# A change to a kernel

A Trainium2 kernel in raw Bass. Each change is traced through the code before it is run; then its result is given, and at the end why.

## The inputs

From the reference program:

~~~python
D_MODEL = 1024
BATCH = 1
SEQ = 256
DEPTH = 1
MIX_WIDTH = D_MODEL
HYENA_WIDTH = MIX_WIDTH // 2
HYENA_ORDER = 2
HYENA_GROUPS = 8
SHORT_CONV_WIDTH = 3
FILTER_EMB_DIM = 33
FILTER_BANDS = (FILTER_EMB_DIM - 1) // 2
FILTER_HIDDEN = 64
DECAY_TARGET = 1e-2
FAST_DECAY_PCT = 0.3
SLOW_DECAY_PCT = 1.5
ATTN_WIDTH = MIX_WIDTH - HYENA_WIDTH
ATTN_HEADS = 4
ATTN_HEAD_DIM = ATTN_WIDTH // (2 * ATTN_HEADS)
Q_BLOCK = 128
HYENA_COLS = (HYENA_ORDER + 1) * HYENA_WIDTH
IN_COLS = HYENA_COLS + 3 * ATTN_WIDTH
N_EXPERTS = 16
EC_CAPACITY_FACTOR = 2
EXPERT_FF = 2816
NORM_EPS = 1e-6
DEPTH_2 = 2
D_FF = 2816
PLE_DIM = 256
CONV_WIDTH = 3
CONV_CH = 512
S5_CH = 512
S5_GROUP = 16
S5_GROUPS = S5_CH // S5_GROUP
S5_STATE = 64
AB_IN = 3 * CONV_CH + S5_CH
N_HEADS = 8
HEAD_DIM = 128
N_KV_HEADS = 2
IDX_HEADS = 8
IDX_DIM = 64
TOPK_MAX = 256
C_SIZES = (N_HEADS * HEAD_DIM, N_KV_HEADS * HEAD_DIM, N_KV_HEADS * HEAD_DIM,
           IDX_HEADS * IDX_DIM, IDX_DIM, IDX_HEADS)
def setup_inputs(seed=0):
    out = dict(first_inputs(seed))
    for name, value in second_inputs(seed + 1).items():
        if name != "x":
            out[name + "_2"] = value
    return out
def setup_inputs(seed=0):
    import zlib
    import numpy as np
    out = dict(_drawn_inputs(seed))
    spreads = {}
    factors = {'filt_freq': 2.883,
     'hyena_norm_g': 3.883,
     'lambda_k1': 3.225,
     'lambda_k2': 2.883,
     'subln_g': 4.519,
     'ffn_norm_g': 4.702,
     'final_norm_g': 8.278,
     's5_lam_re_2': 64.0,
     's5_lam_im_2': 64.0,
     's5_log_dt_2': 64.0,
     's5_b_re_2': 64.0,
     's5_b_im_2': 64.0,
     's5_c_re_2': 64.0,
     's5_c_im_2': 64.0,
     's5_b_glu_2': 64.0,
     's5_w_glu_2': 2.764}
    for name, (base, spread) in spreads.items():
        noise = np.random.default_rng([zlib.crc32(name.encode()), seed]).standard_normal(out[name].shape)
        drawn = base * np.exp(spread * noise) if base else spread * noise
        out[name] = jnp.asarray(drawn.astype(out[name].dtype))
    for name, factor in factors.items():
        out[name] = (out[name] * factor).astype(out[name].dtype)
    return out
~~~

## The kernel

This version passes the check below. Parts that the changes do not touch are left out, as marked.

~~~python
import math
from contextlib import ExitStack
import numpy as np
import concourse.bass as bass
from concourse import mybir
F32 = mybir.dt.float32
F32R = mybir.dt.float32r
I32 = mybir.dt.int32
ALU = mybir.AluOpType
ACT = mybir.ActivationFunctionType
AX = mybir.AxisListType.X
P = 128
S = 256
ST = S // P
D = 1024
DK = D // P
EPS = 1e-6
# ... lines 18 to 23 left out
HEADS, DH = 4, 64
LAM_INIT = 0.8 - 0.6 * math.exp(0.0)
NE, CAP, FF = 16, 32, 2816
NG = 4
FG = FF // NG
# ... lines 29 to 35 left out
DOWN_UNITS = len(DOWN_TILES) * NG // DOWN_LOADS
# ... lines 37 to 42 left out
QH, HD, KVH, IH, ID = 8, 128, 2, 8, 64
TOPK = 64
C_IN = QH * HD + 2 * KVH * HD + IH * ID + ID + IH
SLOT = 3072
SLOTS = 8
WIDE_SLOT = 2 * FF
EXPERT_LOADS = DK + DOWN_LOADS
WIDE = 6
READY = 12
FIRST_WIDE = DK + 3
WIDE_USES = EXPERT_LOADS * NE
# ... lines 54 to 59 stand in the diff
NARROW = 5
S5_SLOTS = 6
S2 = S // 2
ARENA = 16256
NARROW_USES = FF // P + S5_SLOTS + 3
WORK = 12288
FIX = {}
_at = 0
for _n, _w in [("ident", P), ("ones", P), ("group_mean", P), ("mask_b", 2), ("seed1", P), ("seed2", P), ("slot_no", CAP),
# ... lines 69 to 76 left out
for _n, _w in [("ident", P), ("attn_g", DK), ("conv_w", 36), ("conv_b", 12), ("filt", 3), ("zT", S), ("w1", HID), ("w2", HID)]:
# ... lines 78 to 102 left out
class Ring:
    def __init__(self):
        self.marks = [0] * READY
        self.last = [-1] * READY
# ... lines 107 to 118 left out
    def landing(self, n, dmas=1):
        s = self.slot_of(n)
        self.marks[s] += 16 * dmas
        self.mark[n] = self.marks[s]
        self.freed[n] = self.last[s] + 1
        self.last[s] = n
        return self.mark[n]
# ... lines 126 to 146 left out
def setup(nc, stack):
    k = Core()
    k.nc = nc
    base = -(-nc.sbuf_base // 32) * 32
# ... lines 151 to 153 left out
    k.early = place("early", EARLY_AT, [P, WIDE_SLOT], F32)
# ... lines 155 to 172 left out
    k.ps = stack.enter_context(nc.psum_tensor("ps", [P, 8, 512], F32))
# ... lines 174 to 178 left out
    k.h_splits = k.w_splits = k.w_highs = 0
    made = {}
    def sem(name):
        if name not in made:
            made[name] = stack.enter_context(nc.semaphore(name))
        return made[name]
    k.sem = sem
    k.vector_order, k.pool_order = InOrder(sem("vector_order")), InOrder(sem("pool_order"))
    k.slot_ready = [k.sem(f"slot_ready{i}") for i in range(READY)]
    k.ready = lambda n: k.slot_ready[Ring.slot_of(n)]
    k.slot_freed = k.sem("slot_freed")
    k.use = Ring()
# ... lines 191 to 193 left out
    k.ident = fix(k, "ident")
# ... lines 195 to 204 left out
def wide_slot(k, n, first_one=False):
    if first_one and n in EARLY_LOADS:
        return k.early[:, 0:WIDE_SLOT]
    if first_one and n == ONCE_LOAD:
        return k.arena[:, HT0:HT0 + WIDE_SLOT]
    where, at = WIDE_AT[place_of(n if first_one else n + EXPERT_LOADS)]
    return {"ring": k.ring, "work": k.work}[where][:, at:at + WIDE_SLOT]
def area(core, at, width, /, **shape):
    return view(core.arena[:, R0 + at:R0 + at + width], **shape)
# ... lines 214 to 220 left out
def load_slots(k, sync, weights):
    for n, pairs in weights:
        if k.use.freed[n]:
            sync.wait_ge(k.slot_freed, k.use.freed[n])
        for dst, src in pairs:
            sync.dma_start(dst, src).then_inc(k.ready(n), 16)
# ... lines 227 to 233 left out
    step(vector.scalar_tensor_tensor(out=out, in0=n, scalar=-c1, in1=angle, op0=ALU.mult, op1=ALU.add))
    step(vector.scalar_tensor_tensor(out=out, in0=n, scalar=-c2, in1=out, op0=ALU.mult, op1=ALU.add))
    step(vector.scalar_tensor_tensor(out=out, in0=n, scalar=-c3, in1=out, op0=ALU.mult, op1=ALU.add))
# ... lines 237 to 251 left out
def prologue_buffers(k):
# ... lines 253 to 270 left out
    b.ident, b.attn_g, b.conv_w, b.conv_b, b.filt = (table(n) for n in ("ident", "attn_g", "conv_w", "conv_b", "filt"))
# ... lines 272 to 280 left out
    b.Y = work(k, 6144, 2048, m=FM)
# ... lines 282 to 285 left out
    three, four, five = (lambda at, w, n=n: k.ring[:, n * SLOT + at:n * SLOT + at + w] for n in (3, 4, 5))
# ... lines 287 to 294 left out
    b.sq = view(five(2048, 1024), n=2)
# ... lines 296 to 310 left out
def prologue(k, t, first_out):
    sem = k.sem
# ... lines 313 to 318 left out
    square_sum, root, normed, x_square = sem("ms_ready"), sem("ms_root"), sem("normed"), sem("x_square")
# ... lines 320 to 333 left out
    sq_put, ms_done, at_root, at_inverse = sem("sq_put"), sem("ms_done"), sem("at_root"), sem("at_inverse")
    k.h_splits, k.w_splits, k.w_highs = DK, W_IN_TILES, W_IN_TILES
# ... lines 336 to 349 left out
    scale = DH ** -0.5
# ... lines 351 to 360 left out
    def load(sync):
# ... lines 362 to 366 left out
        for n in range(1, DK - 2):
            sync.dma_start(slot(k, n), t["w_in_tiles"][n]).then_inc(k.ready(n), 16)
# ... lines 369 to 377 left out
        sync.dma_start(slot(k, DK - 1), t["w_in_tiles"][DK - 1]).then_inc(k.ready(DK - 1), 16)
        sync.wait_ge(convolved, 12)
        sync.dma_start(slot(k, DK - 2), t["w_in_tiles"][DK - 2]).then_inc(k.ready(DK - 2), 16)
    def tensor(pe):
# ... lines 382 to 477 left out
        def turn(h):
# ... lines 479 to 509 left out
        for bank in range(4):
# ... lines 511 to 563 left out
        for n in range(2):
            pe.wait_ge(sq_put, n + 1)
# ... lines 566 to 583 left out
        for n in range(first_out, first_out + 3):
            pe.wait_ge(k.ready(n), k.use.mark[n])
# ... lines 586 to 595 left out
    def scalar(act):
        def high(c):
            if c < 3:
                act.wait_ge(w_first_loaded[c], 16)
            elif c % 3 == 0:
                act.wait_ge(k.ready(c // 3), 16)
            act.activation(k.w_high[:, c % HIGHS], raw(c), ACT.Copy).then_inc(win_high, 1)
        def put(c):
# ... lines 604 to 607 left out
            else:
                act.activation(b.qk[:, c - 12, :], k.ps[:, c % 3, 0:S], ACT.Copy).then_inc(copied, 1)
        def put_values(i):
            act.wait_ge(column_done, COLUMNS + 1 + i)
            act.activation(b.v[:, i, :], k.ps[:, 6 + i, :], ACT.Copy).then_inc(copied, 1)
# ... lines 613 to 617 left out
        def sine(layer):
# ... lines 619 to 622 left out
            for ti in range(ST):
                arg = b.arg[ti * HID:(ti + 1) * HID, :]
                first = 1 if ti == 0 else 0
                for part in range(2):
                    act.activation(b.hid_pairs[0:HID, part, ti, :], arg, ACT.Sin)
                    last = act.activation(b.hid_pairs[HID:2 * HID, part, ti, first:], arg[:, first:], ACT.Sin,
                                          scale=1.0 if part == 0 else -1.0)
            last.then_inc(sin_done, 1)
        def put_z(o):
            for ti in range(ST):
                act.wait_ge(z_turned, ST * o + ti + 1)
                act.activation(b.zs[:, ti, :], k.ps[:, ti, :], ACT.Copy).then_inc(z_put, 1)
        def skipped(o, c):
            act.wait_ge(gated, HC * (o - 1) + c + 1) if o else act.wait_ge(convolved, 8 + c + 1)
            act.activation(b.zsk[:, c, :], z[:, c, :], ACT.Copy,
                           scale=fix(k, "skip")[:, 4 * o + c:4 * o + c + 1]).then_inc(skip_put, 1)
        def frequency(i):
            order, mm = i // (FM + 1), i % (FM + 1)
            if mm in (1, 3):
                act.wait_ge(freq_ready, i + 1)
                act.activation(b.K[:, order, mm, :], filter_bank(i), ACT.Copy).then_inc(freq_put, 1)
            if mm == FM:
                act.wait_ge(mixed_dve, 2 * order + 1)
                act.activation(b.Kn[:, order, :], b.K[:, order, 0, :], ACT.Copy).then_inc(freq_put, 1)
                act.wait_ge(freq_put, FREQ_PUTS * order + 3)
                act.activation(b.Kn[0:1, order, :], b.K[0:1, order, 1, :], ACT.Copy).then_inc(freq_put, 1)
# ... lines 649 to 652 left out
                act.activation(b.K[0:1, order, 3, :], filter_bank(i)[32:33, :], ACT.Copy).then_inc(freq_put, 1)
        def exponentials(h):
            act.wait_ge(score_put, h + 1)
            for n in range(4):
                act.activation(b.s[:, h % 2, n, :], b.s[:, h % 2, n, :], ACT.Exp, scale=-1.0,
                               bias=m[:, 8 + 4 * (h % 2) + n:9 + 4 * (h % 2) + n],
                               accum_out=m[:, 16 + 4 * (h % 2) + n:17 + 4 * (h % 2) + n]).then_inc(exp_done, 1)
        def turned(h):
            act.wait_ge(a_turned, h + 1)
            act.activation(b.aT[:, h % 2], k.ps[:, 6, :].rearrange("p (t s) -> p t s", t=ST), ACT.Copy).then_inc(aT_put, 1)
        def output(h):
            act.wait_ge(o_done, h + 1)
            act.activation(b.oT[:, h, :], k.ps[:, 7, 0:S], ACT.Copy).then_inc(o_put, 1)
        def square(c):
            act.wait_ge(gated, HC + c + 1)
            act.activation(b.tmp[:, c, :], z[:, c, :], ACT.Square).then_inc(hy_square, 1)
# ... lines 669 to 671 left out
        act.activation(b.xn[:, 0, :], k.x[:, 0, :], ACT.Square, accum_out=stat[:, 0:1]).then_inc(x_square, 1)
        act.wait_ge(square_sum, 1)
        act.activation(stat[:, 2:4], stat[:, 2:4], ACT.Sqrt).then_inc(root, 1)
        high(0)
        for i, kk in enumerate(KK_ORDER):
# ... lines 677 to 679 left out
            act.activation(k.hT_high[:, kk, :], x_bank(kk), ACT.Copy, scale=b.attn_g[:, kk:kk + 1]).then_inc(hT_high, 1)
# ... lines 681 to 719 left out
        for n in range(2):
            act.wait_ge(o_put, HEADS)
            act.activation(b.sq[:, n, :], b.oT[:, 2 * n:2 * n + 2, :], ACT.Square).then_inc(sq_put, 1)
# ... lines 723 to 725 left out
        act.activation(at_rms, k.ps[:, 6, 0:8], ACT.Sqrt, scale=1.0 / P, bias=eps).then_inc(at_root, 1)
# ... lines 727 to 729 left out
        act.activation(b.hy_m, k.ps[:, 5, 0:4 * HC], ACT.Sqrt, bias=eps).then_inc(at_root, 1)
    def vector(dve):
        step = k.vector_order.on(dve)
# ... lines 733 to 779 left out
        def real_part(o):
            dve.wait_ge(product_put, 8 * o + 8)
            dve.tensor_tensor(b.Y[:, 1, :], b.prods[1][:, 0, :], b.prods[1][:, 1, :], ALU.subtract).then_inc(mixed_dve, 1)
# ... lines 783 to 822 left out
        dve.tensor_scalar(stat[:, 2:4], stat[:, 0:2], 1.0 / D, EPS, ALU.mult, ALU.add).then_inc(square_sum, 1)
        layer_arg(0)
        dve.wait_ge(root, 1)
# ... lines 826 to 829 left out
        for i, kk in enumerate(KK_ORDER):
# ... lines 831 to 899 left out
    def gpsimd(pool):
        step = k.pool_order.on(pool)
# ... lines 902 to 905 left out
        for h in range(HEADS):
            pool.tensor_scalar(b.bias[:, h], b.dist, -slopes[h] / scale, None, ALU.mult).then_inc(bias_put, 1)
        for o in range(NORD):
# ... lines 909 to 912 left out
            pool.tensor_tensor(b.Y[:, 0, :], first[:, 0, :], first[:, 1, :], ALU.subtract).then_inc(mixed, 1)
            pool.wait_ge(product_put, 8 * o + 4)
            pool.tensor_tensor(b.Y[:, 2, :], first[:, 2, :], first[:, 3, :], ALU.add).then_inc(mixed, 1)
            pool.wait_ge(product_put, 8 * o + 6)
            pool.tensor_tensor(b.Y[:, 3, :], second[:, 2, :], second[:, 3, :], ALU.add).then_inc(mixed, 1)
    return load, Stage(tensor, scalar, vector, gpsimd)
def mixer_part(k, pe, first, t, chunks, done=None):
    for half in range(2):
        for kk in chunks:
# ... lines 922 to 927 left out
def mixer_out(k, first, mixT, seed=None, put=None):
    out_done = k.sem("out_done")
    def tensor(pe):
        for n in range(first, first + 3):
            pe.wait_ge(k.ready(n), k.use.mark[n])
# ... lines 933 to 943 left out
def routing(k, first_out):
    sem = k.sem
    out_done = sem("out_done")
    ms_ready, rt_root, r_ready, normed = sem("ms_ready"), sem("ms_root"), sem("rt_h_ready"), sem("normed")
# ... lines 948 to 1007 left out
    def tensor(pe):
# ... lines 1009 to 1011 left out
        for t in range(ST):
            pe.wait_ge(normed, 2 + t + 1)
            for half in range(2):
                for j in range(4):
                    kk = 4 * half + j
                    last = pe.transpose(k.ps[:, 4 + 2 * t + half, j * P:(j + 1) * P], k.x[:, t, kk * P:(kk + 1) * P], k.ident)
# ... lines 1018 to 1026 left out
        for t in range(ST):
            last = pe.transpose(k.ps[:, 1, t * NE:(t + 1) * NE], logitT[0:NE, t * P:(t + 1) * P], k.ident[0:NE, 0:NE])
        last.then_inc(aff_turned, 1)
        keep_busy(k, pe, 7, 5)
        pe.wait_ge(aff_ready, 3)
        for t in range(ST):
            last = pe.transpose(k.ps[0:NE, 2, t * P:(t + 1) * P], aff[:, t, :], k.ident)
        last.then_inc(aff_turned, 1)
        keep_busy(k, pe, 7, 12)
        pe.wait_ge(slots_ready, 1)
        for t in range(ST):
            last = pe.transpose(k.ps[:, 3, t * NE:(t + 1) * NE], count[0:NE, t * P:(t + 1) * P], k.ident[0:NE, 0:NE])
        last.then_inc(slots_turned, 1)
        keep_busy(k, pe, 7, 1)
    def scalar(act):
        def put_turned(t):
            for half in range(2):
                act.wait_ge(hT_bank, 4 + 2 * t + half + 1)
                act.activation(k.hT[:, 4 * half:4 * half + 4, t * P:(t + 1) * P],
                               k.ps[:, 4 + 2 * t + half, :].rearrange("p (k s) -> p k s", k=4), ACT.Copy).then_inc(xT_put, 1)
        def scaled(t):
            act.activation(h[:, t, :], k.x[:, t, :], ACT.Copy, scale=m[:, 4 + t:5 + t]).then_inc(r_ready, 1)
            act.activation(h_parts[0][:, t, :], k.x[:, t, :], ACT.Copy, scale=m[:, 4 + t:5 + t]).then_inc(h_high, 1)
        put_turned(0)
        act.wait_ge(ms_ready, 2)
        act.activation(m[:, 2:4], m[:, 2:4], ACT.Sqrt).then_inc(rt_root, 1)
# ... lines 1053 to 1056 left out
        for t in range(ST):
            act.activation(aff[:, t, :], logit[:, t, :], ACT.Exp, bias=m[:, 6 + t:7 + t],
                           accum_out=m[:, 8 + t:9 + t]).then_inc(aff_exp, 1)
        scaled(1)
        for kk in range(DK):
            act.wait_ge(xin_done, kk + 1)
            act.activation(k.xfirst[:, kk, :], k.ps[:, 4 + kk % 4, 0:CAP], ACT.Copy,
                           scale=fix(k, "ffn_g")[:, kk:kk + 1]).then_inc(xin_put, 1)
    def put_gathered(act):
        for kk in range(DK):
            act.wait_ge(xin_done, DK + kk + 1)
            act.activation(k.xin[:, kk, :], k.ps[:, 4 + kk % 4, :], ACT.Copy,
                           scale=fix(k, "ffn_g")[:, kk:kk + 1]).then_inc(xin_put, 1)
    k.put_gathered = put_gathered
    def vector(dve):
        step = k.vector_order.on(dve)
# ... lines 1073 to 1087 left out
        dve.tensor_scalar(m[:, 2:4], m[:, 0:2], 1.0 / D, EPS, ALU.mult, ALU.add).then_inc(ms_ready, 1)
        dve.wait_ge(rt_root, 2)
        dve.reciprocal(m[:, 4:6], m[:, 2:4]).then_inc(r_ready, 1)
# ... lines 1091 to 1099 left out
        step(dve.reciprocal(m[:, 8:10], m[:, 8:10]))
# ... lines 1101 to 1103 left out
        for r in range(CAP // 8):
# ... lines 1105 to 1112 left out
        dve.tensor_tensor(pick[:, :, 0:CAP], slot_of[:, :, 0:1].to_broadcast([P, ST, CAP]),
                          fix(k, "slot_no").unsqueeze(1).to_broadcast([P, ST, CAP]), ALU.is_equal).then_inc(pick_ready, 1)
        for t in range(ST):
            dve.tensor_tensor(pick[:, t, CAP:].rearrange("p (e c) -> p e c", e=NE - 1),
                              slot_of[:, t, 1:].unsqueeze(2).to_broadcast([P, NE - 1, CAP]),
                              fix(k, "slot_no").unsqueeze(1).to_broadcast([P, NE - 1, CAP]),
                              ALU.is_equal).then_inc(pick_ready, 1)
        dve.wait_ge(pick_ready, 1 + ST)
        for t in range(ST):
            dve.tensor_tensor(pickw[:, t, :].rearrange("p (e c) -> p e c", e=NE),
                              pick[:, t, :].bitcast(F32).rearrange("p (e c) -> p e c", e=NE),
                              aff[:, t, :].unsqueeze(2).to_broadcast([P, NE, CAP]), ALU.mult).then_inc(weight_ready, 1)
# ... lines 1125 to 1130 left out
def experts(k, base, expert_w, final_norm_g, rates):
    nc = k.nc
    sem = k.sem
    x_ready, gate_up_done, silu_put, hidden_put = sem("ex_x_ready"), sem("gate_up_done"), sem("silu_put"), sem("hidden_put")
    turned, hidT_put, hidT_rest_put, down_done, y_put = sem("ex_turned"), sem("hidT_put"), sem("hidT_rest_put"), sem("down_done"), sem("y_put")
    xe = area(k, 7680, 256, k=DK)
    silu = area(k, 2048, FG)
    hidden = area(k, 2048 + FG, FG)
    hidT = area(k, 7936, (FT + 1) * P, m=FT + 1)
    k.final_g = area(k, 10880, DK)
# ... lines 1141 to 1146 stand in the diff
    for e in range(2, NE):
        for n in range(per):
            k.use.landing(base + per * e + n)
    for n in range(per - WIDE, per):
        where, at = WIDE_AT[place_of(EXPERT_LOADS + n)]
        if where == "ring":
            k.use.hold([c for c in range(SLOTS) if c * SLOT < at + WIDE_SLOT and at < (c + 1) * SLOT], base + per * (NE - 1) + n)
    k.use.hold([EARLY_READY], base + EARLY_LOADS[1])
# ... lines 1155 to 1161 stand in the diff
                    if n == 0:
                        sync.wait_ge(k.slot_freed, DK)
                    elif where == "work":
                        sync.wait_ge(mix_put, 2 + HC)
                    elif at >= 2 * WIDE_SLOT:
                        sync.wait_ge(mix_put, 2)
                    elif at == WIDE_SLOT:
                        sync.wait_ge(k.slot_freed, DK + 1)
                    else:
                        sync.wait_ge(k.slot_freed, DK + 3)
                elif first_one and n == ONCE_LOAD:
                    sync.wait_ge(sem("logits_done"), 1)
                elif first_one:
                    sync.wait_ge(k.slot_freed, base + n - WIDE - 1)
                elif second_one and n < 3:
                    sync.wait_ge(k.slot_freed, per + (base + n - WIDE - 1))
# ... lines 1178 to 1189 stand in the diff
        with pool.Fori(1, NE) as e:
            pool.wait_ge(gate_up_done, e + 1)
            pool.tensor_copy(xe, k.xin[:, :, bass.ds(e * CAP, CAP)]).then_inc(x_ready, 1)
    def tensor(pe):
        pe.sem_inc(gate_up_done, 1)
        def expert(e, last_one=False, first_one=False):
            if first_one:
# ... lines 1197 to 1200 left out
            if last_one:
                pe.wait_ge(y_put, NE)
                for n, bank in enumerate(EARLY_BANKS):
                    weighted_sum(k, pe, range(NG - 1), n // 2, n % 2, bank).then_inc(sem("sum_done"), 1)
            for kk in range(DK):
                if first_one:
# ... lines 1207 to 1209 left out
                pe.wait_ge(k.ready(base + kk) if first_one else k.ready(base + per + kk), landed(e, kk))
                weights = wide_slot(k, kk, first_one)
                for w in range(2):
                    for half in range(2):
                        for g in range(NG):
                            at = w * FF + g * FG + half * FH
                            last = pe.matmul(k.ps[32 * g:32 * g + CAP, 2 * w + half, 0:FH],
                                             k.xfirst[:, kk, :] if first_one else xe[:, kk, :], weights[:, at:at + FH],
# ... lines 1218 to 1221 left out
            if first_one:
# ... lines 1223 to 1226 left out
            for m in range(FT + 1):
                w = P if m < FT else FR
                last = pe.transpose(k.ps[0:w, 4 + m // 4, (m % 4) * P:(m % 4 + 1) * P], hidden[:, m * P:m * P + w], k.ident)
                if m == 0:
                    last.then_inc(k.slot_freed, 1)
            last = pe.transpose(k.ps[:, 5, 2 * P:3 * P], hidden[:, FG - P:FG], k.ident)
            last.then_inc(turned, 1)
            pe.wait_ge(hidT_put, e + 1)
            pe.wait_ge(hidT_rest_put, e + 1)
            pe.wait_ge(y_put, e + 1)
# ... lines 1237 to 1244 stand in the diff
                                     wide_slot(k, n, first_one)[:, unit * 256:(unit + 1) * 256],
                                     start=(i == 0), stop=(i == len(DOWN_TILES) - 1))
                if n < per - 1:
                    last.then_inc(k.slot_freed, 1)
            last.then_inc(down_done, 1)
            pe.drain().then_inc(k.slot_freed, 1)
        expert(0, first_one=True)
        with pe.Fori(1, NE - 1) as e:
            expert(e)
        expert(NE - 1, last_one=True)
    def scalar(act):
# ... lines 1256 to 1258 left out
        def gate(e):
            act.wait_ge(gate_up_done, e + 2)
            for half in range(2):
                act.activation(silu[:, half * FH:(half + 1) * FH], k.ps[:, half, 0:FH], ACT.Silu).then_inc(silu_put, 1)
        def put_hidden(e):
            act.wait_ge(turned, e + 1)
            act.activation(hidT[:, 0:4, :], k.ps[:, 4, :], ACT.Copy).then_inc(hidT_put, 1)
        gate(0)
        k.put_gathered(act)
        put_hidden(0)
        with act.Fori(1, NE) as e:
            gate(e)
            put_hidden(e)
# ... lines 1272 to 1278 stand in the diff
                                         k.ps[:, 2 + half, 0:FH], ALU.mult)
            last.then_inc(hidden_put, 1)
            between(dve)
            dve.wait_ge(turned, four * NG + (i + 1))
            dve.tensor_copy(hidT[:, 4, :], k.ps[:, 5, 0:P])
# ... lines 1284 to 1289 stand in the diff
            last.then_inc(y_put, 1)
        for i in range(NG):
            expert(0, i, *([k.put_weights] if i == 0 else []))
        with dve.Fori(1, NE // NG - 1) as four:
            for i in range(NG):
                expert(four, i)
        for i in range(NG - 1):
            expert(NE // NG - 1, i)
        step = k.vector_order.on(dve)
        for n, bank in enumerate(EARLY_BANKS):
# ... lines 1300 to 1306 stand in the diff
    for _ in range(count):
        pe.matmul(k.ps[:, bank, 0:256], k.ident, k.arena[:, 0:256], start=True, stop=True)
def weighted_sum(k, pe, parts, t, half, bank):
    for q in parts:
        last = pe.matmul(k.ps[:, bank, :], k.weightT[:, q, t * P:(t + 1) * P], k.Y[:, q, half * 512:(half + 1) * 512],
                         start=(q == parts[0]), stop=(q == parts[-1]))
    return last
class Turn:
    def __init__(self, k):
        self.k, self.x_put, self.bank = k, k.sem("x_put"), k.sem("x_turned")
        self.act_put, self.dve_put = k.sem("hT_act"), k.sem("hT_dve")
        k.hT_act, k.hT_dve = 4, 4
        k.source = self
    def wait(self, engine, t, kk):
        engine.wait_ge((self.dve_put, self.act_put)[kk // 2 % 2], 2 * (kk // 4) + kk % 2 + 1)
    def wait_tile(self, engine, t):
        engine.wait_ge(self.act_put, 4)
# ... lines 1324 to 1335 stand in the diff
        for b in banks:
            engine.wait_ge(self.bank, b + 1)
            for i in range(2):
                kk = 2 * b + i
                write(k.hT[:, kk, :], k.ps[:, 4 + b, i * S:(i + 1) * S], k.final_g[:, kk:kk + 1])
    def scalar(self, act):
        self.copy(act, lambda out, src, g: act.activation(out, src, ACT.Copy, scale=g).then_inc(self.act_put, 1), (1, 3))
    def vector(self, dve):
        self.copy(dve, lambda out, src, g: dve.tensor_scalar(out, src, g, None, ALU.mult).then_inc(self.dve_put, 1), (0, 2))
def experts_combine(k):
    sem = k.sem
# ... lines 1347 to 1371 stand in the diff
        for t in range(ST):
            for half in range(2):
# ... lines 1374 to 1390 stand in the diff
    def __init__(self, high, low, by_tile=False):
        self.high, self.low, self.by_tile = high, low, by_tile
class NormAndTurn:
    def __init__(self, k, sums_done, sums_before, factor, bank=4, ahead=0, seed=None, gap=None, middle=None, behind=None):
        sem = k.sem
        self.bank, self.ahead = bank, ahead
        self.spare = (7, 0) if bank == 4 else (7, 7)
# ... lines 1398 to 1405 left out
        self.var_ready, self.root, self.ab_ready = sem("ln_var_ready"), sem("ln_root"), sem("ln_ab_ready")
# ... lines 1407 to 1420 left out
    def tensor(self, pe):
        k = self.k
        keep_busy(k, pe, self.spare[0], self.ahead)
        if self.gap:
            self.gap(pe)
        for t in range(ST):
            if t:
                if self.middle:
                    self.middle(pe)
                else:
                    keep_busy(k, pe, self.spare[0], 3)
            for half in range(2):
                pe.wait_ge(self.normed[t], 2 * self.u + half + 1)
                for j in range(4):
                    kk = 4 * half + j
                    last = pe.transpose(k.ps[:, self.bank + 2 * t + half, j * P:(j + 1) * P], k.x[:, t, kk * P:(kk + 1) * P], k.ident)
# ... lines 1437 to 1442 left out
    def copy(self, engine, write, t, half, put):
        k = self.k
        engine.wait_ge(self.turned, 2 * ST * self.u + 2 * t + half + 1)
        for j in range(4):
            kk = 4 * half + j
            g, b = (fix(k, n)[:, DK * self.u + kk:DK * self.u + kk + 1] for n in ("ln_g", "ln_b"))
            write(k.hT[:, kk, t * P:(t + 1) * P], k.ps[:, self.bank + 2 * t + half, j * P:(j + 1) * P], g, b).then_inc(put, 1)
    def scalar(self, act):
        k = self.k
        for t in range(ST):
            act.wait_ge(self.var_ready, ST * self.u + t + 1)
            act.activation(self.of(t, 14), self.of(t, 14), ACT.Sqrt).then_inc(self.root, 1)
            if t == 0:
                act.wait_ge(self.ab_ready, self.u + 1)
                for half in range(2):
                    act.activation(k.x[:, 0, half * 512:(half + 1) * 512], k.ps[:, half, :], ACT.Identity,
                                   scale=self.of(0, 15), bias=self.of(0, 16)).then_inc(self.normed[0], 1)
        write = lambda out, src, g, b: act.activation(out, src, ACT.Identity, scale=g, bias=b)
# ... lines 1461 to 1480 left out
    def vector(self, dve):
        k = self.k
        step = k.vector_order.on(dve)
# ... lines 1484 to 1489 left out
        def scale(t):
            dve.wait_ge(self.root, ST * self.u + t + 1)
            step(dve.reciprocal(self.of(t, 15), self.of(t, 14)))
# ... lines 1493 to 1497 left out
        scale(0).then_inc(self.ab_ready, 1)
        statistics(1, 1)
        variance(1)
        step(scale(1))
        for half in range(2):
# ... lines 1503 to 1510 left out
        for kk in range(DK):
# ... lines 1512 to 1514 left out
        for kk in range(DK):
# ... lines 1516 to 1524 left out
def ffn(k, u, base, slots=SLOTS, beside=None, project=None):
    sem = k.sem
    (h_high, h_split, w13_high, w2_high, w13_split, w2_split, pair_done, silu_put, hidden_put,
     hidden_high, hidden_split, sums_done) = (
        sem(f"ffn_{s}") for s in ("h_high", "h_split", "w13_high", "w2_high", "w13_split", "w2_split", "pair_done", "silu_put", "hidden_put", "hidden_high", "hidden_split",
# ... lines 1530 to 1543 left out
    bank = lambda c, w: 4 + 2 * (c % 2) + w
    assert R0 + 3072 <= ARENA - PARTS
    before = FC * u
    h_before, w_before, high_before = k.h_splits, k.w_splits, k.w_highs
    k.h_splits, k.w_splits, k.w_highs = h_before + DK, w_before + 2 * FC, high_before + 2 * FC
    UNROLL = slots if slots % 2 == 0 else 2 * slots
    TURNS = FC // UNROLL
    def landed(c, e):
        return e * (16 * UNROLL // slots) + k.use.mark[base + c]
# ... lines 1553 to 1594 left out
        pair(0, first_one=True)
# ... lines 1596 to 1607 left out
    def pair_high(act, c, w, e=0):
        if w == 0:
            act.wait_ge(k.ready(base + c), landed(c, e))
        act.activation(k.w13[:, c % 2, w, 0], raw(c, w), ACT.Copy).then_inc(w13_high, 1)
# ... lines 1612 to 1622 left out
    def high(act, kk, cols):
        act.activation(k.hsplit[:, kk, 0, cols], k.hT[:, kk, cols], ACT.Copy).then_inc(h_high, 1)
# ... lines 1625 to 1631 left out
        for kk in range(4):
            low(dve, kk, slice(0, S))
    k.begin["first lows", u] = first_half
    def scalar(act):
        def down_high(c, e=0):
            if c:
                act.wait_ge(k.slot_freed, e * UNROLL + (base + c - 1))
            act.activation(k.w2[:, c % 2, 0], slot(k, base + c)[:, 2 * D:3 * D], ACT.Copy).then_inc(w2_high, 1)
        def chunk(c, e=0):
            for w in range(2):
                act.wait_ge(pair_done, e * (2 * UNROLL) + (2 * (before + c) + w + 1))
                act.activation(sums[:, w, :], k.ps[:, bank(c, w), S:2 * S], ACT.Copy).then_inc(rest_put, 1)
            act.wait_ge(sum_put, e * (2 * UNROLL) + (2 * (before + c) + 1))
            act.activation(silu[:, c % 2, :], sums[:, 0, :], ACT.Silu).then_inc(silu_put, 1)
# ... lines 1646 to 1650 left out
            act.activation(k.hidsplit[:, c % 2, 0], hidden[:, c % 2, :], ACT.Copy).then_inc(hidden_high, 1)
# ... lines 1652 to 1676 left out
    def vector(dve):
# ... lines 1678 to 1681 left out
        def chunk(c, e=0):
            for w in range(2):
                dve.wait_ge(rest_put, e * (2 * UNROLL) + (2 * (before + c) + w + 1))
                dve.tensor_tensor(sums[:, w, :], sums[:, w, :], k.ps[:, bank(c, w), 0:S], ALU.add).then_inc(sum_put, 1)
            dve.wait_ge(silu_put, e * UNROLL + (before + c + 1))
# ... lines 1687 to 1743 left out
        step, sm = self.k.vector_order.on(dve), self.sm
# ... lines 1745 to 1751 left out
        step(dve.scalar_tensor_tensor(out=sm(5), in0=sm(4), scalar=-1.0, in1=sm(4), op0=ALU.mult, op1=ALU.max))
# ... lines 1753 to 1775 left out
    return area(k, 3072, 2048, n=4), s5_upper(k, 6144, 2048, n=4)
# ... lines 1777 to 1785 left out
        step, sm = k.pool_order.on(pool), s5_small(k)
# ... lines 1787 to 1846 left out
def conv_s5(k, base):
    sem = k.sem
# ... lines 1849 to 1875 left out
    k.h_splits, k.w_splits, k.w_highs = h_before + DK, w_before + len(DVE_LOWS), high_before + len(ROUNDED)
    conv_w = fix(k, "conv_w2")
    out_done = sem("out_done")
    def h_high_of(act, kk, cols):
        if kk == 0:
            act.wait_ge(q["bc_put"], 1)
        act.activation(hT_high[:, kk, cols], k.hT[:, kk, cols], ACT.Copy).then_inc(h_high, 1)
# ... lines 1883 to 1902 left out
    def put_high(act, i):
        act.wait_ge(k.ready(base + i // 3), k.use.mark[base + i // 3])
        act.activation(column_high(i), raw(i), ACT.Copy).then_inc(w_high, 1)
# ... lines 1906 to 1937 left out
    def tensor(pe):
        def column(i, rows=range(DK)):
            if i in PLAIN:
                pe.wait_ge(k.ready(base + i // 3), k.use.mark[base + i // 3])
# ... lines 1942 to 2027 left out
        for n in range(n_out, n_out + 3):
            pe.wait_ge(k.ready(n), k.use.mark[n])
        pe.wait_ge(q["ya_put"], 2)
        for kk in range(2):
# ... lines 2032 to 2043 left out
        for kk in range(2, 4):
# ... lines 2045 to 2055 left out
    def scalar(act):
        def copied(i):
            act.wait_ge(q["column_done"], B["column_done"] + i + 1)
            if i < 4:
                out, bank = by_parity(u[:, i, :]), column_bank(i).rearrange("p (t two) -> p two t", two=2)
            else:
                out, bank = gates[:, (i - 4) // 3, (i - 4) % 3, :], column_bank(i)
            act.activation(out, bank, ACT.Copy).then_inc(q["copied"], 1)
        for n in range(4):
            act.wait_ge(q["bc_turned"], n + 1)
            act.activation(bT[:, n], k.ps[:, n, :].rearrange("p (q c) -> p q c", q=4), ACT.Copy).then_inc(q["bc_put"], 1)
# ... lines 2067 to 2087 left out
        step = k.vector_order.on(dve)
# ... lines 2089 to 2166 left out
def projection(k, base):
# ... lines 2168 to 2170 left out
    def project(pe, t):
        if t == 0:
            pe.wait_ge(k.ready(n_proj), k.use.mark[n_proj])
        for half in range(2):
# ... lines 2175 to 2180 left out
def ple(k, u, base, project, out=None):
    sem = k.sem
    proj_done, gate_done, sig_put, part_put, turned, x_put, stored = (
        sem(f"ple_{s}") for s in ("proj_done", "gate_done", "sig_put", "part_put", "turned", "x_put", "stored"))
    before = 2 * ST * u
    h_high, h_split, w_high, w_split = (sem(f"ffn_{s}") for s in ("h_high", "h_split", "w13_high", "w13_split"))
    h_before, w_before, high_before = k.h_splits, k.w_splits, k.w_highs
    k.h_splits, k.w_splits, k.w_highs = h_before + ST * DK, w_before + DK, high_before + DK
# ... lines 2189 to 2193 left out
    def h_high_of(act, kk, cols):
        act.activation(k.hsplit[:, kk, 0, cols], k.hT[:, kk, cols], ACT.Copy).then_inc(h_high, 1)
# ... lines 2196 to 2200 left out
    def put_high(act, kk):
        if kk % 3 == 0:
            act.wait_ge(k.ready(base + kk // 3), k.use.mark[base + kk // 3])
        act.activation(w_parts(kk)[0], raw(kk), ACT.Copy).then_inc(w_high, 1)
# ... lines 2205 to 2209 left out
        for kk in (2, 3):
# ... lines 2211 to 2213 left out
    class Put:
        def wait(self, engine, t, kk):
            engine.wait_ge(x_put, before + 2 * t + kk // 4 + 1)
        def wait_tile(self, engine, t):
            engine.wait_ge(x_put, before + 2 * t + 2)
    k.source = put = Put()
    def tensor(pe):
# ... lines 2221 to 2232 left out
        def turn(i):
# ... lines 2234 to 2256 left out
        for kk in range(4, DK):
# ... lines 2258 to 2271 left out
    def store(act, i):
        t, cols = i // 2, slice((i % 2) * 512, (i % 2 + 1) * 512)
        act.wait_ge(x_put, before + i + 1)
        act.dma_start(out[0, t * P:(t + 1) * P, cols], k.x[:, t, cols]).then_inc(stored, 16)
    def vector(dve):
        dve.wait_ge(w_split, w_before + 4)
        for kk in range(4, DK):
# ... lines 2279 to 2283 left out
        def add(i):
            t, half = i // 2, i % 2
            dve.wait_ge(turned, before + i + 1)
            if out is None:
                x = k.hT[:, 4 * half:4 * half + 4, t * P:(t + 1) * P]
                dve.tensor_tensor(x, x, k.ps[:, i, :].rearrange("p (k s) -> p k s", k=4), ALU.add).then_inc(x_put, 1)
            else:
                dve.wait_ge(part_put, before + i + 1)
                dve.tensor_tensor(k.x[:, t, half * 512:(half + 1) * 512], sig[:, i, :], k.ps[:, i, :],
                                  ALU.add).then_inc(x_put, 1)
# ... lines 2294 to 2308 left out
def sparse_attention(k, base, causal, positions):
    sem = k.sem
# ... lines 2311 to 2350 left out
    scale = HD ** -0.5
# ... lines 2352 to 2356 left out
    k.h_splits, k.w_splits, k.w_highs = h_before + ST * DK, w_before + 2 * C_SLOTS - len(POOL_LOWS), high_before + 2 * (C_SLOTS - 1)
# ... lines 2358 to 2382 left out
    def h_high_of(act, kk, cols):
        act.activation(k.c_hT_high[:, kk, cols], k.hT[:, kk, cols], ACT.Copy).then_inc(h_high, 1)
# ... lines 2385 to 2393 left out
    def tensor(pe):
        def columns(n, between=lambda kk: None):
# ... lines 2396 to 2451 left out
        def turn(h):
# ... lines 2453 to 2509 left out
    def scalar(act):
        def high(n):
            act.wait_ge(k.ready(base + n), k.use.mark[base + n])
            for half in range(2):
                act.activation(w_part(n, 0)[:, rows(half)], by_chunk(slot(k, base + n), n)[:, rows(half)],
                               ACT.Copy).then_inc(w_high, 1)
# ... lines 2516 to 2568 left out
        def exponentials(h):
            act.wait_ge(q["score_put"], B["score_put"] + h + 1)
            for t in range(ST):
                act.activation(s[:, h % 4, t, seen(t)], s[:, h % 4, t, seen(t)], ACT.Exp, scale=-1.0, bias=neg(h)[:, t:t + 1],
                               accum_out=total(h)[:, t:t + 1]).then_inc(q["exp_done"], 1)
        def output(h):
            act.wait_ge(q["o_done"], B["o_done"] + h + 1)
            act.activation(mixT[:, h, :], k.ps[:, 4 + h % 2, 0:S], ACT.Copy).then_inc(q["o_put"], 1)
# ... lines 2577 to 2583 left out
    def vector(dve):
        step = k.vector_order.on(dve)
# ... lines 2586 to 2594 left out
        step(dve.scalar_tensor_tensor(out=arg[:, 1], in0=arg[:, 0], scalar=-1.0, in1=arg[:, 0], op0=ALU.mult, op1=ALU.max))
# ... lines 2596 to 2637 left out
        def inverse(h):
            dve.wait_ge(q["exp_done"], B["exp_done"] + 2 * h + 2)
            dve.reciprocal(total(h), total(h)).then_inc(q["vector_put"], 1)
# ... lines 2641 to 2654 left out
        step = k.pool_order.on(pool)
# ... lines 2656 to 2658 left out
        for half in range(2):
# ... lines 2660 to 2673 left out
    def first_columns(pool):
        step = k.pool_order.on(pool)
        pool.wait_ge(k.ready(base), k.use.mark[base])
        for half in range(2):
# ... lines 2678 to 2894 left out
~~~

## The check

Each version is built for the chip and then run in the instruction-level simulator with its race detector on. The run must end, and the outputs must be finite and agree with the reference within bounds. A version can fail by a data race, a semaphore race, a deadlock, NaN or inf, wrong values, a read of memory that it has not written, or a refusal by the build. The simulator fills memory that was never written with NaN and refuses most reads of bytes that still belong to an earlier tile.

## Change 1, to the kernel above

~~~diff
--- before.py
+++ after.py
@@ -54,6 +54,7 @@
 WIDE_AT = [("ring", 3 * WIDE_SLOT), ("ring", 2 * WIDE_SLOT), ("work", 0), ("work", WIDE_SLOT), ("ring", WIDE_SLOT), ("ring", 0)]
 EARLY_AT, EARLY_READY, EARLY_LOADS = 4 * WIDE_SLOT, 5, (0, WIDE + 2)
 ONCE_READY, ONCE_LOAD = 4, WIDE + 1
+FINAL_UNITS = 16
 RING = EARLY_AT + WIDE_SLOT
 DMA_SCRATCH = 1024
 FIRST_NARROW = FIRST_WIDE + WIDE_USES
@@ -1141,6 +1142,9 @@
     k.Y = area(k, 3584, NG * D, q=NG)
     mix_put = sem("mix_put")
     per = EXPERT_LOADS
+    final_part = sem("ffn_w13_split")
+    k.w_splits += 16
+    final_mark = k.w_splits
     first_mark = [k.use.landing(base + n) for n in range(per)]
     mark = [k.use.landing(base + per + n) for n in range(per)]
     again = 16 * per // WIDE
@@ -1155,7 +1159,7 @@
     def landed(e, n):
         return first_mark[n] if isinstance(e, int) and e == 0 else (e - 1) * again + mark[n]
     def load(sync):
-        def expert(e, first_one=False, second_one=False):
+        def expert(e, first_one=False, second_one=False, last_one=False):
             for n in range(per):
                 if first_one and n <= WIDE:
                     where, at = WIDE_AT[place_of(n)]
@@ -1178,12 +1182,17 @@
                 else:
                     sync.wait_ge(k.slot_freed, e * per + (base + n - WIDE + 1))
                 ready = k.ready(base + n) if first_one else k.ready(base + per + n)
+                if last_one and n == per - 1:
+                    for a, z, landing in ((0, FINAL_UNITS * 256, final_part), (FINAL_UNITS * 256, WIDE_SLOT, ready)):
+                        sync.dma_start(wide_slot(k, n)[:, a:z], expert_w[e, n, :, a:z]).then_inc(landing, 16)
+                    continue
                 sync.dma_start(wide_slot(k, n, first_one),
                                expert_w[bass.ds(e, 1), n].rearrange("e p f -> p (e f)")).then_inc(ready, 16)
         expert(0, first_one=True)
         expert(1, second_one=True)
-        with sync.Fori(2, NE) as e:
+        with sync.Fori(2, NE - 1) as e:
             expert(e)
+        expert(NE - 1, last_one=True)
     def gpsimd(pool):
         pool.wait_ge(sem("weight_ready"), 2)
         pool.wait_ge(sem("xin_put"), 2 * DK)
@@ -1237,8 +1246,13 @@
             for n in range(DK, per):
                 if last_one:
                     keep_busy(k, pe, 3, 4)
-                pe.wait_ge(k.ready(base + n) if first_one else k.ready(base + per + n), landed(e, n))
+                if last_one and n == per - 1:
+                    pe.wait_ge(final_part, final_mark)
+                else:
+                    pe.wait_ge(k.ready(base + n) if first_one else k.ready(base + per + n), landed(e, n))
                 for unit in range(DOWN_UNITS):
+                    if last_one and n == per - 1 and unit == FINAL_UNITS:
+                        pe.wait_ge(k.ready(base + per + n), landed(e, n))
                     i, j = divmod((n - DK) * DOWN_UNITS + unit, NG)
                     g, m = DOWN_TILES[i]
                     last = pe.matmul(k.ps[32 * j:32 * j + CAP, 6, 0:256], hidT[:, m, 32 * g:32 * g + CAP],
@@ -1272,7 +1286,7 @@
     def vector(dve):
         dve.sem_inc(y_put, 1)
         rates.vector(dve)
-        def expert(four, i, between=lambda dve: None):
+        def expert(four, i, between=lambda dve: None, last_one=False):
             for half in range(2):
                 dve.wait_ge(silu_put, four * (2 * NG) + (2 * i + half + 1))
                 last = dve.tensor_tensor(hidden[:, half * FH:(half + 1) * FH], silu[:, half * FH:(half + 1) * FH],
@@ -1284,6 +1298,11 @@
             dve.tensor_copy(hidT[0:FR, 5, :], k.ps[0:FR, 5, P:2 * P])
             dve.tensor_copy(hidT[FR:P, 5, 0:P - CAP], k.ps[FR:P, 5, 2 * P + CAP:3 * P]).then_inc(hidT_rest_put, 1)
             dve.wait_ge(down_done, four * NG + (i + 1))
+            if last_one:
+                for g in (0, 2):
+                    dve.tensor_copy(k.Y[CAP * i:CAP * (i + 1), four, g * 256:(g + 1) * 256],
+                                    k.ps[32 * g:32 * g + CAP, 6, 0:256]).then_inc(y_put, 1)
+                return
             for g in range(NG):
                 last = dve.tensor_copy(k.Y[CAP * i:CAP * (i + 1), bass.ds(four, 1), g * 256:(g + 1) * 256]
                                        .rearrange("p q d -> p (q d)"), k.ps[32 * g:32 * g + CAP, 6, 0:256])
@@ -1300,7 +1319,7 @@
             dve.wait_ge(sem("sum_done"), n + 1)
             part = k.x[:, n // 2, (n % 2) * 512:(n % 2 + 1) * 512]
             step(dve.tensor_tensor(part, part, k.ps[:, bank, :], ALU.add))
-        expert(NE // NG - 1, NG - 1)
+        expert(NE // NG - 1, NG - 1, last_one=True)
     return load, Stage(tensor, scalar, vector, gpsimd)
 EARLY_BANKS = (7, 4, 5, 6)
 def keep_busy(k, pe, bank, count):
@@ -1324,12 +1343,18 @@
         engine.wait_ge(self.dve_put, 4)
     def tensor(self, pe):
         k = self.k
-        pe.wait_ge(self.x_put, 2 * ST)
-        for b in range(4):
-            for j in range(4):
-                kk, t = 2 * b + j // 2, j % 2
-                last = pe.transpose(k.ps[:, 4 + b, j * P:(j + 1) * P], k.x[:, t, kk * P:(kk + 1) * P], k.ident)
-            last.then_inc(self.bank, 1)
+        for t in range(ST):
+            if t:
+                keep_busy(k, pe, 3, 2)
+            for kk in range(DK):
+                if t and kk >= 4:
+                    pe.wait_ge(k.sem("sq_put"), 2 + ST + 1)
+                else:
+                    pe.wait_ge(self.x_put, 2 + t)
+                last = pe.transpose(k.ps[:, 4 + kk // 2, (kk % 2) * S + t * P:(kk % 2) * S + (t + 1) * P],
+                                    k.x[:, t, kk * P:(kk + 1) * P], k.ident)
+                if t and kk % 2:
+                    last.then_inc(self.bank, 1)
     def copy(self, engine, write, banks):
         k = self.k
         engine.wait_ge(k.sem("g_loaded"), 16)
@@ -1347,25 +1372,31 @@
     sum_done, x_summed, squared = sem("sum_done"), sem("hy_square"), sem("sq_put")
     summed_before, squared_before = HC, 2
     ms_ready, root, y_put = sem("ms_ready"), sem("ms_root"), sem("y_put")
-    sq, act_sq = area(k, 1024, 1024), area(k, 0, 1024)
+    act_sq = area(k, 0, 2048, t=ST)
     m = misc(k, 10, 30)
     turn = Turn(k)
+    act_y = sem("silu_put")
     def tensor(pe):
-        pe.wait_ge(y_put, NE + 1)
         for t in range(ST):
             for half in range(2):
+                pe.wait_ge(y_put, NE + half + 1)
+                pe.wait_ge(act_y, 2 * NE + half + 1)
                 weighted_sum(k, pe, [NG - 1], t, half, 2 * t + half).then_inc(sum_done, 1)
-        keep_busy(k, pe, 7, 7)
+        keep_busy(k, pe, 7, 5)
         turn.tensor(pe)
     def scalar(act):
         act.wait_ge(sem("down_done"), NE)
+        for g in (1, 3):
+            act.activation(k.Y[P - CAP:P, NG - 1, g * 256:(g + 1) * 256], k.ps[32 * g:32 * g + CAP, 6, 0:256],
+                           ACT.Copy).then_inc(act_y, 1)
         k.begin[0].scalar(act)
-        act.wait_ge(x_summed, summed_before + 2)
-        act.activation(act_sq, k.x[:, 0, :], ACT.Square, accum_out=m[:, 0:1]).then_inc(squared, 1)
-        act.wait_ge(ms_ready, 3)
-        act.activation(m[:, 2:4], m[:, 2:4], ACT.Sqrt).then_inc(root, 1)
+        for t in range(ST):
+            act.wait_ge(x_summed, summed_before + 2 * t + 2)
+            act.activation(act_sq[:, t, :], k.x[:, t, :], ACT.Square, accum_out=m[:, t:t + 1]).then_inc(squared, 1)
+            act.wait_ge(ms_ready, 3 + t)
+            act.activation(m[:, 2 + t:3 + t], m[:, 2 + t:3 + t], ACT.Sqrt).then_inc(root, 1)
         act.wait_ge(x_summed, summed_before + 2 * ST + 1)
-        act.activation(k.x[:, 0, :], k.x[:, 0, :], ACT.Copy, scale=m[:, 4:5]).then_inc(turn.x_put, 2)
+        act.activation(k.x[:, 1, 512:], k.x[:, 1, 512:], ACT.Copy, scale=m[:, 5:6]).then_inc(squared, 1)
         turn.scalar(act)
     def vector(dve):
         step = k.vector_order.on(dve)
@@ -1374,17 +1405,21 @@
                 dve.wait_ge(sum_done, 4 + 2 * t + half + 1)
                 part = k.x[:, t, half * 512:(half + 1) * 512]
                 dve.tensor_tensor(part, part, k.ps[:, 2 * t + half, :], ALU.add).then_inc(x_summed, 1)
-        dve.wait_ge(x_summed, summed_before + 2 * ST)
-        step(dve.tensor_tensor_reduce(sq, k.x[:, 1, :], k.x[:, 1, :], 1.0, 0.0, ALU.mult, ALU.add, m[:, 1:2]))
-        dve.wait_ge(squared, squared_before + 1)
-        dve.tensor_scalar(m[:, 2:4], m[:, 0:2], 1.0 / D, EPS, ALU.mult, ALU.add).then_inc(ms_ready, 1)
-        dve.wait_ge(root, 3)
-        dve.reciprocal(m[:, 4:6], m[:, 2:4]).then_inc(x_summed, 1)
-        dve.wait_ge(x_summed, summed_before + 2 * ST + 1)
-        dve.tensor_scalar(k.x[:, 1, :], k.x[:, 1, :], m[:, 5:6], None, ALU.mult).then_inc(turn.x_put, 2)
+        for t in range(ST):
+            dve.wait_ge(squared, squared_before + t + 1)
+            dve.tensor_scalar(m[:, 2 + t:3 + t], m[:, t:t + 1], 1.0 / D, EPS, ALU.mult, ALU.add).then_inc(ms_ready, 1)
+            dve.wait_ge(root, 3 + t)
+            if t == 0:
+                step(dve.reciprocal(m[:, 4:5], m[:, 2:3]))
+                dve.tensor_scalar(k.x[:, 0, :], k.x[:, 0, :], m[:, 4:5], None, ALU.mult).then_inc(turn.x_put, 2)
+            else:
+                dve.reciprocal(m[:, 5:6], m[:, 3:4]).then_inc(x_summed, 1)
+                dve.wait_ge(x_summed, summed_before + 2 * ST + 1)
+                dve.tensor_scalar(k.x[:, 1, 0:512], k.x[:, 1, 0:512], m[:, 5:6], None, ALU.mult).then_inc(turn.x_put, 1)
         turn.vector(dve)
     def gpsimd(pool):
-        pool.wait_ge(turn.x_put, 2 * ST)
+        pool.wait_ge(turn.x_put, 2 + 1)
+        pool.wait_ge(squared, squared_before + ST + 1)
         k.begin[0].gpsimd(pool)
     return Stage(tensor, scalar, vector, gpsimd)
 class Splits:
~~~

### Trace

1. The diff, in order.
   - Constants: `FINAL_UNITS = 16`.
   - `experts` set-up: `final_part` is the semaphore `ffn_w13_split`, `k.w_splits` grows by 16, and `final_mark` takes the new value.
   - `load`: expert 15 leaves the Fori, and its last load is split at column 4096.
   - `experts` tensor: the last load is awaited in two parts, at units 0 and 16.
   - `experts` vector: in expert 15, DVE copies only g = 0 and 2, with one `y_put` each.
   - `Turn.tensor`: transposes run tile by tile over banks 4-7, with `keep_busy` on bank 3.
   - `experts_combine`: ACT copies g = 1 and 3 (`silu_put`). Squares, roots and scaling run per tile, through `sq_put`, `hy_square`, `ms_ready`, `ms_root` and `x_put`. The Pool waits change.

2. Split load. For e = 15, n = 11 (per = 8 + 4 if `DOWN_LOADS` is 4), the pieces are `0:4096` and `4096:5632`, and together they cover WIDE_SLOT = 2·2816. Both follow the unchanged `sync.wait_ge(k.slot_freed, e * per + (base + n - WIDE + 1))`. The destination `wide_slot(k, n)` equals the old one with `first_one=False`. Does the ready mark still add up? The ring counts 16 for this load, and exactly one piece increments `ready` by 16, so `landed(15, n)` is reached. Fori(2, 15) plus expert 15 gives the same experts as Fori(2, 16).

3. PE side. Unit u reads columns 256u to 256u+256. Units 0 to 15 end at 4096, which the first piece covers, and `unit == FINAL_UNITS` waits for the second before column 4096 is read. `DOWN_UNITS` is not fully printed. With slots of 22·256 columns it is at most 22, and no unit before 16 touches the second piece.

4. Can another increment satisfy `final_mark`? `ffn_w13_split` is also raised by split work counted in `k.w_splits`. Later stages take `w_before = k.w_splits`, so they are shifted by 16 if built after `experts`, which the ring numbering suggests. The prologue sets the total to W_IN_TILES. On this path, Pool's first FFN work comes after `pool.wait_ge(squared, squared_before + ST + 1)`, and `k.begin[0].scalar(act)` comes after `down_done` 16, which PE reaches only after consuming both pieces. No printed later increment can overtake the DMA.

   The Trainium skill's DMA page advises a dedicated semaphore that is 0 at first DMA use and waits in multiples of 16. This one is shared and starts at W_IN_TILES. That page's arithmetic says that only the full increment means landed, and the wait asks for prior total + 16, so the value itself is sound. Whether the builder objects to sharing is not printed; it remains a residual risk.

5. Y counts. `y_put` is seeded with 1 and has 16 after experts 0-14. The last expert gives 17 (g = 0) and 18 (g = 2). `silu_put` has 2 per expert, so 32, and ACT's two copies make 33 and 34. PE waits 17 and 33 for half 0 (columns 0-511, g = 0 and 1), then 18 and 34 for half 1. DVE's largest `silu_put` wait is 3·8 + 2·3 + 1 + 1 = 32, already met before `down_done` 16. The counts agree with what each half reads.

6. Bank 6 is now read by two engines at once. DVE reads partitions 0-31 and 64-95, ACT reads 32-63 and 96-127. The PSUM page states that different quadrants of one bank run clean. The writes go to `k.Y[96:128, 3]` in disjoint 256-column blocks. ACT may read PSUM fp32 and write SBUF, and the code already moves ACT results to other partitions in `b.hid_pairs[HID:2 * HID, ...]`. There is no collision.

7. Does `keep_busy(k, pe, 3, 2)` overwrite bank 3 before DVE reads the t = 1, half 1 sum? PE first passed `x_put` ≥ 2 in the t = 0 transposes. That increment sits on DVE's scaling of `x[:, 0]`, issued after all four adds. Issue alone is no proof, but before that scaling DVE used `step`, and it waited `root` 3. `x_summed` 8 is not awaited there. The PSUM page describes a strict FIFO queue, and the vector page an engine whose next op, if held, starts once the pipe empties, with exceptions about visibility. The adds only read PSUM, and a read must be finished before its own result can be written. By those pages, the later op's completion follows the earlier add's read. Existing code counts on the same property with one `last.then_inc(y_put, 1)` for four copies. The bank 3 question closes on that FIFO rule.

8. `keep_busy` also reads `k.arena[:, 0:256]`. If that range belongs to `k.hT`, could it race with `Turn.copy`? The copies wait on `self.bank`, raised only for `t and kk % 2`, after the bank 3 matmuls. The tensor page says matmuls complete in program order. The read therefore precedes the write.

9. Transpose layout. Old column j·128 with kk = 2b + j//2, t = j%2 equals the new (kk%2)·256 + t·128. For t = 0, kk = 7 this is bank 7, column 256; for t = 1, kk = 7 it is bank 7, column 384. Banks are signalled at kk = 1, 3, 5, 7, giving 1 to 4, as `wait_ge(self.bank, b + 1)` wants. Overwriting bank 6 follows `y_put` 18 and `silu_put` 34, so both of its readers are done.

10. Norm counts. Adds raise `x_summed` to 5, 6, 7, 8. ACT waits 6 for t = 0 and squares (`sq_put` 3); DVE waits 3 and raises `ms_ready` to 3; ACT takes the root (3); DVE takes the reciprocal and scales x0 (`x_put` 2). For t = 1: x_summed 8, `sq_put` 4, `ms_ready` 4, root 4, reciprocal `x_summed` 9. DVE and ACT then scale halves of x1 (`x_put` 3, `sq_put` 5). PE waits 2, 3 and 5, and Pool waits 3 and 5. Every wait has its producer and there is no cycle.

11. Hazards in this chain. x0 is rewritten after `squared` 3, x1 after `squared` 4, so the square reads are done. `m[:, 5]` is read by both engines after `x_summed` 9. `m[:, 4]` passes through `step` before its use. ACT's accumulators, columns 0 and 1, are read by DVE only after the square's increment.

12. `act_sq` covers area 0-2047, which the removed `sq` and `act_sq` covered together; `silu` begins at 2048. The removed DVE scratch write at 1024 becomes an ACT write, and DVE waits `squared` 4 before it leaves. Nothing there is newly exposed.

13. `ms_ready`, `ms_root` and `sq_put` end higher and `x_put` lower (3, not 4). No printed later wait names them with an absolute count; unprinted stages are not visible.

14. No certain fault appears. The riskiest new access is the bank 3 filler, closed by `pe.wait_ge(self.x_put, 2 + t)` at t = 0. The shared DMA semaphore is the next concern, closed by `k.w_splits += 16` for the counts and by the order traced in step 4. The forecast is a pass, with doubt left for left-out users of the reused semaphores.

Verdict before the run: it passes the check (chance of passing: 77 in 100).

### Result

The version passed the check. It also gave the right result on a Trainium2 chip.

## Why change 1 passed

A near version failed with a semaphore race:

~~~text
SemaphoreRace: PE (I-2317) waits for semaphore $110 slot_ready8 >= 528, which can be met by SP (I-277) (incremented it to 528) and also by SP (I-278) (incremented it to 544): on hardware the wait may pass after either.
~~~

From that version to this one:

~~~diff
--- before.py
+++ after.py
@@ -1143,4 +1143,7 @@
     mix_put = sem("mix_put")
     per = EXPERT_LOADS
+    final_part = sem("ffn_w13_split")
+    k.w_splits += 16
+    final_mark = k.w_splits
     first_mark = [k.use.landing(base + n) for n in range(per)]
     mark = [k.use.landing(base + per + n) for n in range(per)]
@@ -1148,5 +1151,5 @@
     for e in range(2, NE):
         for n in range(per):
-            k.use.landing(base + per * e + n, 2 if (e, n) == (NE - 1, per - 1) else 1)
+            k.use.landing(base + per * e + n)
     for n in range(per - WIDE, per):
         where, at = WIDE_AT[place_of(EXPERT_LOADS + n)]
@@ -1181,6 +1184,6 @@
                 ready = k.ready(base + n) if first_one else k.ready(base + per + n)
                 if last_one and n == per - 1:
-                    for a, z in ((0, FINAL_UNITS * 256), (FINAL_UNITS * 256, WIDE_SLOT)):
-                        sync.dma_start(wide_slot(k, n)[:, a:z], expert_w[e, n, :, a:z]).then_inc(ready, 16)
+                    for a, z, landing in ((0, FINAL_UNITS * 256, final_part), (FINAL_UNITS * 256, WIDE_SLOT, ready)):
+                        sync.dma_start(wide_slot(k, n)[:, a:z], expert_w[e, n, :, a:z]).then_inc(landing, 16)
                     continue
                 sync.dma_start(wide_slot(k, n, first_one),
@@ -1244,8 +1247,11 @@
                 if last_one:
                     keep_busy(k, pe, 3, 4)
-                pe.wait_ge(k.ready(base + n) if first_one else k.ready(base + per + n), landed(e, n))
+                if last_one and n == per - 1:
+                    pe.wait_ge(final_part, final_mark)
+                else:
+                    pe.wait_ge(k.ready(base + n) if first_one else k.ready(base + per + n), landed(e, n))
                 for unit in range(DOWN_UNITS):
                     if last_one and n == per - 1 and unit == FINAL_UNITS:
-                        pe.wait_ge(k.ready(base + per + n), landed(e, n) + 16)
+                        pe.wait_ge(k.ready(base + per + n), landed(e, n))
                     i, j = divmod((n - DK) * DOWN_UNITS + unit, NG)
                     g, m = DOWN_TILES[i]
@@ -1342,5 +1348,8 @@
                 keep_busy(k, pe, 3, 2)
             for kk in range(DK):
-                pe.wait_ge(self.x_put, 2 + kk // 4 + 1 if t else 2)
+                if t and kk >= 4:
+                    pe.wait_ge(k.sem("sq_put"), 2 + ST + 1)
+                else:
+                    pe.wait_ge(self.x_put, 2 + t)
                 last = pe.transpose(k.ps[:, 4 + kk // 2, (kk % 2) * S + t * P:(kk % 2) * S + (t + 1) * P],
                                     k.x[:, t, kk * P:(kk + 1) * P], k.ident)
@@ -1388,5 +1397,5 @@
             act.activation(m[:, 2 + t:3 + t], m[:, 2 + t:3 + t], ACT.Sqrt).then_inc(root, 1)
         act.wait_ge(x_summed, summed_before + 2 * ST + 1)
-        act.activation(k.x[:, 1, 512:], k.x[:, 1, 512:], ACT.Copy, scale=m[:, 5:6]).then_inc(turn.x_put, 1)
+        act.activation(k.x[:, 1, 512:], k.x[:, 1, 512:], ACT.Copy, scale=m[:, 5:6]).then_inc(squared, 1)
         turn.scalar(act)
     def vector(dve):
@@ -1410,5 +1419,6 @@
         turn.vector(dve)
     def gpsimd(pool):
-        pool.wait_ge(turn.x_put, 2 * ST)
+        pool.wait_ge(turn.x_put, 2 + 1)
+        pool.wait_ge(squared, squared_before + ST + 1)
         k.begin[0].gpsimd(pool)
     return Stage(tensor, scalar, vector, gpsimd)
~~~

The easiest place to break is the split last load: two DMAs in flight, with PE starting on the first piece before the second lands.

In the near version both pieces ran `.then_inc(ready, 16)`. PE waited for `landed(e, n)`, then for `landed(e, n) + 16`. The message says the wait `slot_ready8 >= 528` "can be met by SP (I-277)" at 528 "and also by SP (I-278)" at 544. Those are likely the two pieces, and the wait likely the one before unit 0. The rule comes from the message, and the Trainium skill's DMA page agrees: completions of two DMAs sharing a semaphore can mix, so the threshold does not show which piece landed.

Here the pair `(0, FINAL_UNITS * 256, final_part), (FINAL_UNITS * 256, WIDE_SLOT, ready)` gives each piece its own semaphore. PE waits `pe.wait_ge(final_part, final_mark)` first, and `landed(e, n)` at unit 16. `k.w_splits += 16` keeps the borrowed semaphore's later counts consistent, and the ring again counts one landing.

The same pattern stood in the near version's `x_put`: DVE and ACT each added 1 for their half of `x[:, 1]`, while PE waited for 3. That likely second race was not run to a report. Moving ACT's increment to `squared` and waiting for `2 + ST + 1` removes it.

The trace in hindsight. The forecast was right. Steps 2 and 4 decided it: one piece increments `ready`, the other `final_part`, whose total rises by 16. Step 10 gave the right counts, 3 for `x_put` and 5 for `sq_put`, but did not ask whether DVE and ACT could have shared one semaphore. Step 14 ranked the bank 3 filler first, while the near version broke on the split load; its second concern was the borrowed `ffn_w13_split`, not two pieces on one semaphore. Steps 4 and 13 left users of the reused semaphores open, and step 8 the place of `k.hT`, in left-out lines. The check reported no race over those semaphores or bank 3. The correct chip result shows one good outcome, not that every chip timing is safe.

To carry over. When one load is split in two so that a consumer can start on the first piece, or two engines each finish half of a tile, check that each separately awaited half has a semaphore whose threshold only that half's completion can meet.
